# A change to a kernel

A Trainium2 kernel in raw Bass for eight cores. Each change is traced through the code before it is run; then its result is given, and at the end why.

## The inputs

From the reference program:

~~~python
D_MODEL = 1024
BATCH = 1
SEQ = 512
DEPTH = 1
N_META = 16
CHUNK = 64
PAD = CHUNK - N_META
M_HEADS = 4
R_HEADS = 4
HEAD_DIM = D_MODEL // (M_HEADS + R_HEADS)
M_WIDTH = M_HEADS * HEAD_DIM
R_WIDTH = R_HEADS * HEAD_DIM
MIX_WIDTH = M_WIDTH + R_WIDTH
PROJ_WIDTH = 4 * M_WIDTH + 4 * R_WIDTH + 2 * M_HEADS
PEER_HEADS = 8
PEER_KEYS = 128
PEER_EXPERTS = PEER_KEYS * PEER_KEYS
PEER_TOPK = 16
PEER_QDIM = 256
PEER_TOKEN_BLOCK = 256
ROPE_BASE = 10000.0
EPS = 1e-6
kernel_name = "hymba_mlstm_retnet_peer_block"
F32 = jnp.float32
_drawn_inputs = setup_inputs
def setup_inputs(seed: int = 0) -> dict:
    key = jax.random.key(seed)
    ks = jax.random.split(key, 16)
    nrm = jax.random.normal
    x = nrm(ks[0], (BATCH, SEQ, D_MODEL), F32)
    meta_tokens = nrm(ks[1], (N_META, D_MODEL), F32)
    norm1_w = 1.0 + 0.01 * nrm(ks[2], (DEPTH, D_MODEL), F32)
    w_in = nrm(ks[3], (DEPTH, D_MODEL, PROJ_WIDTH), F32) * D_MODEL ** -0.5
    i_bias = 0.1 * nrm(ks[4], (DEPTH, M_HEADS), F32)
    f_bias = jnp.linspace(3.0, 6.0, M_HEADS, dtype=F32)[None, :] + 0.01 * nrm(ks[5], (DEPTH, M_HEADS), F32)
    gate_bias = jnp.concatenate([i_bias, f_bias], axis=-1)
    m_norm_w = 1.0 + 0.01 * nrm(ks[6], (DEPTH, M_WIDTH), F32)
    r_norm_w = 1.0 + 0.01 * nrm(ks[7], (DEPTH, R_WIDTH), F32)
    w_out = nrm(ks[8], (DEPTH, MIX_WIDTH, D_MODEL), F32) * MIX_WIDTH ** -0.5
    norm2_w = 1.0 + 0.01 * nrm(ks[9], (DEPTH, D_MODEL), F32)
    peer_w_query = nrm(ks[10], (DEPTH, D_MODEL, PEER_HEADS * PEER_QDIM), F32) * D_MODEL ** -0.5
    peer_sub_keys = nrm(ks[11], (DEPTH, 2, PEER_KEYS, PEER_QDIM // 2), F32) * (PEER_QDIM // 2) ** -0.5
    peer_w_down = nrm(ks[12], (DEPTH, PEER_EXPERTS, D_MODEL), F32) * D_MODEL ** -0.5
    peer_w_up = nrm(ks[13], (DEPTH, PEER_EXPERTS, D_MODEL), F32) * PEER_HEADS ** -0.5
    final_norm_w = 1.0 + 0.01 * nrm(ks[14], (D_MODEL,), F32)
    return {"x": x, "meta_tokens": meta_tokens, "norm1_w": norm1_w, "w_in": w_in,
            "gate_bias": gate_bias, "m_norm_w": m_norm_w, "r_norm_w": r_norm_w, "w_out": w_out,
            "norm2_w": norm2_w, "peer_w_query": peer_w_query, "peer_sub_keys": peer_sub_keys,
            "peer_w_down": peer_w_down, "peer_w_up": peer_w_up, "final_norm_w": final_norm_w}
def setup_inputs(seed=0):
    import zlib
    import numpy as np
    out = dict(_drawn_inputs(seed))
    spreads = {}
    factors = {'m_norm_w': 23.843, 'r_norm_w': 41.726, 'norm2_w': 21.29, 'final_norm_w': 33.123}
    for name, (base, spread) in spreads.items():
        noise = np.random.default_rng([zlib.crc32(name.encode()), seed]).standard_normal(out[name].shape)
        drawn = base * np.exp(spread * noise) if base else spread * noise
        out[name] = __import__('jax').numpy.asarray(drawn.astype(out[name].dtype))
    for name, factor in factors.items():
        out[name] = (out[name] * factor).astype(out[name].dtype)
    return out
~~~

## The kernel

This version passes the check below. Parts that the changes do not touch are left out, as marked.

~~~python
import math
from contextlib import ExitStack
import concourse.bass as bass
from concourse import mybir
F32 = mybir.dt.float32
F32R = mybir.dt.float32r
F16 = mybir.dt.float16
BF16 = mybir.dt.bfloat16
U32 = mybir.dt.uint32
ALU = mybir.AluOpType
ACT = mybir.ActivationFunctionType
AX = mybir.AxisListType
CORES = 8
P = 128
D = 1024
KD = D // P
SEQ = 512
META = 16
PAD = 16
TOK = PAD + META + SEQ
NQ = SEQ // CORES
MH, RH = 4, 4
NH = MH + RH
HQ = MH * NQ
PH = 8
PAIRS = PH // 2
TOPK = 16
TOP8 = 8
NKEY = 128
EPS = 1e-6
SCALE = P ** -0.5
SMALL = 32
ROWS = [SMALL, P, P, P, P]
KT = len(ROWS)
T0 = [sum(ROWS[:t]) for t in range(KT)]
assert T0[-1] + ROWS[-1] == TOK
OWN = slice(TOK - NQ, TOK)
OWN0 = TOK - NQ - T0[-1]
# ... lines 39 to 46 stand in the diff
F_ROW = 32
# ... lines 48 to 58 stand in the diff
B_END = B_PQ + 4 * PAIRS
C_ONE = 0
C_MASK = P
C_IOTA = C_MASK + 2 * NQ
# ... lines 63 to 70 stand in the diff
FINAL = range(FIRST.stop + RING, B_END)
FIRST_SLOT = 14
# ... lines 73 to 79 stand in the diff
    if B_WO <= b < B_PQ:
        return b - NH
# ... lines 82 to 88 stand in the diff
            return scope.enter_context(nc.sbuf_tensor(name, shape, dt))
        def sem(name):
            return ctx.enter_context(nc.semaphore(name))
        def share_place(name, *groups):
            made, most = [], 0
            for group in groups:
                with ExitStack() as region:
                    made += [sb(n, shape, dt, region) for n, shape, dt in group]
                most = max(most, sum(math.prod(shape[1:]) * (2 if dt in (F16, BF16) else 4) for n, shape, dt in group))
            sb(name, [P, -(-most // 4)])
# ... lines 99 to 104 stand in the diff
        sums = sb("sums", [P, 16])
# ... lines 106 to 108 left out
        wk_h, wk_l, gain2, h_res, h_gained, fgain, hg = share_place(
            "wk_place", [("wk_h", [P, 2, D], F32R), ("wk_l", [P, 2, D], F32R)],
            [(n, [P, D // 2], F32) for n in ("gain2", "h_res", "h_gained", "fgain")] + [("hg", [P, D], F32)])
        with ExitStack() as mixer_rows:
            xn_h = sb("xn_h", [P, KT, D], F32R, mixer_rows)
# ... lines 114 to 120 stand in the diff
            with ExitStack() as region:
                krot = sb("krot", [P, 2, TOK], scope=region)
# ... lines 123 to 125 left out
                prob = sb("prob", [P, KT, HQ], scope=region)
                with ExitStack() as inner:
                    g_rows = sb("g_rows", [MH, 4, TOK], scope=inner)
                pm_h = sb("pm_h", [P, KT, HQ], F32R, region)
                pm_l = sb("pm_l", [P, KT, HQ], F32R, region)
        with ExitStack() as region:
            rows = sb("rows", [P, GRING, 2, D], scope=region)
        with ExitStack() as region:
# ... lines 134 to 141 stand in the diff
        topv = sb("topv", [P, 2, TOPK])
        topi = sb("topi", [P, 2, TOPK], U32)
        topf = sb("topf", [P, 2, TOPK], F16)
        tv = sb("tv", [P, TOPK])
        ti = sb("ti", [P, TOPK], U32)
        sel = sb("sel", [P, 2, TOP8])
        tj = sb("tj", [P, 2, TOP8, 2], U32)
        eidx = sb("eidx", [P, PAIRS, TOPK], U32)
        dist = sb("dist", [P, PAIRS, TOPK])
        expd = sb("expd", [P, PAIRS, TOPK])
        den = sb("den", [P, PAIRS, 2])
# ... lines 153 to 160 stand in the diff
        xq = sb("xq", [P, KD, NQ])
        ones_r = sb("ones_r", [P, P], F32R)
        gb = sb("gb", [G_ROWS, 1])
        own_rows = sb("own_rows", [MH, 2, NQ])
        u_col = sb("u_col", [P, KT, MH])
        qT = sb("qT", [P, 2, HQ])
        qrot = sb("qrot", [P, HQ])
        tmp = sb("tmp", [P, 2, HQ])
        floor_bc = sb("floor_bc", [P, HQ])
# ... lines 170 to 175 left out
        ps = ctx.enter_context(nc.psum_tensor("ps", [P, 8, 512], F32))
        x_loaded = [sem(f"x_loaded{t}") for t in range(KT)]
        w_loaded = [sem(f"w_loaded{u}") for u in range(RING)]
        gathered = [sem(f"gathered{s}") for s in range(GRING)]
# ... lines 180 to 185 stand in the diff
        act_step, dve_step = sem("act_step"), sem("dve_step")
        nt_r, nt_xn, nt_tr, nt_hi, nt_lo, own_xn, own_tr, xq_act, xq_dve, xn_hi, xn_split = (sem(n) for n in ("nt_r", "nt_xn", "nt_tr", "nt_hi", "nt_lo", "own_xn", "own_tr", "xq_act", "xq_dve", "xn_hi", "xn_split"))
        wg_hi, wg_lo, g_mm, g_an, g_ln, g_u, g_fl, bc_done = (sem(n) for n in ("wg_hi", "wg_lo", "g_mm", "g_an", "g_ln", "g_u", "g_fl", "bc_done"))
        ones_ready, d_pre, d_exp, d_mask, floor_ready = (sem(n) for n in ("ones_ready", "d_pre", "d_exp", "d_mask", "floor_ready"))
        q_ready, qp_done, qp_hi, qp_lo, rot_ready = (sem(n) for n in ("q_ready", "qp_done", "qp_hi", "qp_lo", "rot_ready"))
        s_done, p_ready, p_hi, p_lo, sr_done, pr_ready, pr_hi, pr_lo = (sem(n) for n in ("s_done", "p_ready", "p_hi", "p_lo", "sr_done", "pr_ready", "pr_hi", "pr_lo"))
        den_done, den_read, den_ready, den_turned, pa_done, pa_ready = (
            sem(n) for n in ("den_done", "den_read", "den_ready", "den_turned", "pa_done", "pa_ready"))
        o_ready, mean_ready, hr_ready, yn_ready, y_tr, y_ready = (
            sem(n) for n in ("o_ready", "mean_ready", "hr_ready", "yn_ready", "y_tr", "y_ready"))
# ... lines 196 to 202 stand in the diff
            sem(n) for n in ("h_squared", "h_summed", "y_squared", "y_summed", "f_r", "f_dve"))
        block = ctx.enter_context(nc.Block())
        def per_head(ap):
            return ap.rearrange("p (h q) -> p h q", q=NQ)
# ... lines 207 to 212 left out
        def tile_cols(t):
            return slice(T0[t], T0[t] + ROWS[t])
# ... lines 215 to 227 left out
        q_rows = hx[:, :, :].rearrange("p g n -> p (g n)")
        def two_tiles(ap, b):
            return ap[:, 2 * b:2 * b + 2, :].rearrange("p k n -> p (k n)")
        @block.sync
        def _(sp):
            def load_block(b):
                n = ring_use(b)
                if n >= RING:
                    before = RINGED[n - RING]
                    if before in B_KR:
                        sp.wait_ge(k_lo, B_KR.index(before) + 1)
                    else:
                        sp.wait_ge(w_used, blocks_used(before))
                sp.dma_start(raw[:, n % RING, :], w_blocks[b, :, :]).then_inc(w_loaded[n % RING], 16)
# ... lines 242 to 267 stand in the diff
            sp.dma_start(gain2[:, :], gain2_in).then_inc(res_loaded, 16)
            sp.dma_start(fgain[:, :], final_gain).then_inc(res_loaded, 16)
# ... lines 270 to 280 left out
            sp.wait_ge(f_dve, 1)
            sp.dma_start(out[:, 0:512], hg[0:NQ, 0:512]).then_inc(stored, 16)
# ... lines 283 to 299 stand in the diff
                if n >= 1:
                    pool.wait_ge(xn_split, n)
                low = xn_h[THIRD_ROWS, t, :] if t == 0 else xn_l[:, t, :]
# ... lines 303 to 317 stand in the diff
                nc.gpsimd.indirect_dma_start(out=rows[:, n % GRING, :, :].rearrange("p a d -> p (a d)"), out_offset=None, in_=w_experts,
                                             in_offset=bass.IndirectOffsetOnAxis(ap=eidx[:, i, k:k + 1], axis=0)
                                             ).then_inc(gathered[n % GRING], 16)
        @block.scalar
        def _(act):
            own = [0]
            def link(ins):
                own[0] += 1
                ins.then_inc(act_step, 1)
                act.wait_ge(act_step, own[0])
# ... lines 328 to 334 left out
            def token_rstd(n):
                t = NORM_OF[n]
                r = ROWS[t]
                act.wait_ge(x_loaded[t], 16)
                link(nc.scalar.activation(junk[0:r, :], xf[0:r, t, :], ACT.Square, accum_out=sums[0:r, t:t + 1]))
                link(nc.scalar.activation(sums[0:r, t:t + 1], sums[0:r, t:t + 1], ACT.Ln, bias=EPS, scale=1.0 / D))
                nc.scalar.activation(rstd[0:r, t:t + 1], sums[0:r, t:t + 1], ACT.Exp, scale=-0.5).then_inc(nt_r, 1)
            def high_rows(n):
                t = NORM_OF[n]
                act.wait_ge(nt_xn, n + 1)
# ... lines 345 to 355 stand in the diff
            high_xt(2)
            token_rstd(4)
            high_xt(3)
# ... lines 359 to 386 stand in the diff
                act.wait_ge(ready, 2)
                for part in (THIRD_ROWS, FIRST_ROWS):
                    ins = nc.scalar.copy(dst[part, 0, :], prob[FIRST_ROWS, 0, :])
                ins.then_inc(done, 1)
# ... lines 391 to 401 left out
            def read_heads(g):
# ... lines 403 to 408 stand in the diff
            high_probs(pr_h, pr_ready, pr_hi)
# ... lines 410 to 476 left out
        def _(dve):
            own = [0]
            def step(ins):
                own[0] += 1
                ins.then_inc(dve_step, 1)
            def behind():
                dve.wait_ge(dve_step, own[0])
            def link(ins):
                step(ins)
                behind()
# ... lines 487 to 491 left out
            def norm_rows(n):
                t = NORM_OF[n]
                r = ROWS[t]
                dve.wait_ge(nt_r, n + 1)
# ... lines 496 to 507 stand in the diff
            low_xt(2)
# ... lines 509 to 538 left out
            nc.vector.tensor_tensor(own_rows[:, 1, :], gf[:, OWN], gt[:, OWN], ALU.add).then_inc(g_u, 1)
# ... lines 540 to 546 stand in the diff
                if h >= 2:
                    dve.wait_ge(sr_done, h - 1)
                def halves(ap):
                    return ap.rearrange("p (c n) -> p c n", c=2)
                src = ps[:, 2 * slot:2 * slot + 2, 0:KHALF]
                for a, b in ((high, low), (low, high)):
# ... lines 553 to 579 stand in the diff
                        ins.then_inc(ready, 1)
            def low_probs(dst_h, dst_l, done_h, done_l):
                dve.wait_ge(done_h, 1)
                nc.vector.tensor_tensor(dst_l[:, BIG, :], prob[:, BIG, :], dst_h[:, BIG, :].bitcast(F32), ALU.subtract).then_inc(done_l, 1)
# ... lines 584 to 598 left out
            def head_outputs(g):
                dve.wait_ge(hr_ready, g + 1)
# ... lines 601 to 619 stand in the diff
            link(nc.vector.reciprocal(og[:, :, :], og[:, :, :]))
# ... lines 621 to 639 left out
            def route(i):
                par = i % 2
                first, second = slice(0, TOP8), slice(TOP8, TOPK)
# ... lines 643 to 669 stand in the diff
                behind()
# ... lines 671 to 684 stand in the diff
                nc.vector.scalar_tensor_tensor(rows[:, n % GRING, 0, :], rows[:, n % GRING, 0, :], 1.0, hg[:, :], ALU.mult, ALU.mult,
# ... lines 686 to 709 left out
        def _(pe):
# ... lines 711 to 714 left out
            def block_of(b):
# ... lines 716 to 722 left out
                if b in FINAL:
                    pe.wait_ge(final_loaded, 16 * len(FINAL))
# ... lines 725 to 732 stand in the diff
                    ins.then_inc(w_used, 1)
            def turn_rows(n):
                t = NORM_OF[n]
                r = ROWS[t]
                pe.wait_ge(*((own_xn, 1) if n == 0 else (nt_xn, n + 1)))
                if n >= 2:
                    pe.wait_ge(nt_lo, n - 1)
                for k in range(KD):
                    if n == 0 and k == KD // 2:
                        ins.then_inc(own_tr, 1)
# ... lines 743 to 752 stand in the diff
                for k in range(KD):
# ... lines 754 to 757 left out
            def retention_keys(h):
                pe.wait_ge(k_lo, h + 1)
                if h >= 2:
                    pe.wait_ge(k_turned, h - 1)
                for c in range(2):
                    cols = slice(c * KHALF, (c + 1) * KHALF)
                    for k in range(KD):
                        w = slice(k * P, (k + 1) * P)
# ... lines 766 to 828 stand in the diff
                for t in range(1, KT):
# ... lines 830 to 860 left out
            def residual(bank):
                for half in range(2):
# ... lines 863 to 872 stand in the diff
            pe.wait_ge(den_ready, 1)
# ... lines 874 to 947 left out
    consts = np.zeros((P, C_END), f32)
    half = P // 2
# ... lines 950 to 953 left out
    ret = np.zeros((P, KT, RH, NQ), f32)
# ... lines 955 to 959 left out
    gate_consts, rope = [], []
# ... lines 961 to 972 left out
        rope.append(np.stack([np.cos(ang), sin], axis=1).astype(f32))
    return consts, ret.reshape(P, KT, HQ), gate_consts, rope
def kernel(x, meta_tokens, norm1_w, w_in, gate_bias, m_norm_w, r_norm_w, w_out, norm2_w,
# ... lines 976 to 990 left out
    mv, rk, rv = (columns(part[n]) for n in (2, 5, 6))
    queries = np.concatenate([part[0], part[4]], axis=1).reshape(KD, P, D)
    out_gates = np.stack([part[3], part[7]]).reshape(2, D, 2, 2, P).transpose(1, 3, 0, 2, 4).reshape(KD, P, D)
    mk_turned = np.asarray(part[1]).T.reshape(MH, P, D)
    pq = np.asarray(peer_w_query)[0].reshape(2, 2, 2, P, 2, PAIRS, 2 * P)
# ... lines 996 to 1010 stand in the diff
# ... lines 1011 to 1023 left out
# ... lines 1024 to 1029 stand in the diff
~~~

## The check

Each version is built for the chip and then run in the instruction-level simulator with its race detector on. The run must end, and the outputs must be finite and agree with the reference within bounds. A version can fail by a data race, a semaphore race, a deadlock, NaN or inf, wrong values, a read of memory that it has not written, or a refusal by the build. The simulator fills memory that was never written with NaN and refuses most reads of bytes that still belong to an earlier tile.

## Change 1, to the kernel above

~~~diff
--- before.py
+++ after.py
@@ -39,8 +39,7 @@
 FIRST_ROWS, SECOND_ROWS, THIRD_ROWS = (slice(n * SMALL, (n + 1) * SMALL) for n in range(3))
 STACK = slice(0, 3 * SMALL)
 BIG = slice(1, KT)
-M_AT = [(6, 0), (0, 0), (0, HQ), (1, 0), (1, HQ)]
-R_AT = [(7, 0), (4, 0), (4, HQ), (5, 0), (5, HQ)]
+S_AT = [(7, 0), (4, 0), (4, HQ), (5, 0), (5, HQ)]
 S_ORDER = [1, 2, 3, 4, 0]
 KHALF = TOK // 2
 NORM_OF = [KT - 1] + list(range(KT - 1))
@@ -48,11 +47,11 @@
 G_ROWS = 2 * F_ROW
 G_FIRST = TOK // 2
 RING = 8
-B_Q = 2
-B_KM = B_Q + KD
+B_Q = 0
+B_KM = B_Q + KD + 1
 B_KR_LAST = B_KM + MH
-B_KR = [0, 1, B_KR_LAST, B_KR_LAST + 1]
-B_O = B_KR_LAST + 2
+B_KR = [B_KM - 1] + list(range(B_KR_LAST, B_KR_LAST + RH - 1))
+B_O = B_KR_LAST + RH - 1
 B_V = B_O + KD
 B_WO = B_V + NH
 B_PQ = B_WO + NH
@@ -63,8 +62,9 @@
 C_END = C_IOTA + TOPK
 GRING = 9
 DRING = 4
-PX_BANKS = [[3, 0, 1, 6], [4, 5, 7, 3]]
-O_BANK = 2
+QP_BANK = 4
+PX_BANKS = [[0, 1, 2, 3], [4, 5, 7, 3]]
+O_BANK = 6
 V_BANK = [2, 1]
 Y_BANK = 6
 FIRST = range(B_PQ, B_PQ + 4)
@@ -73,7 +73,7 @@
 def gather_at(i, k):
     return i * TOPK + k
 def blocks_used(b):
-    return b + 1 - B_Q if b < B_KR_LAST else b + 1 - B_Q - 2
+    return b + 1 if b < B_KM else b if b < B_KR_LAST else b + 1 - RH
 def ring_use(b):
     if b < B_V:
         return b
@@ -82,7 +82,7 @@
     return b - NH - len(FIRST) if FIRST.stop <= b < FINAL.start else None
 RINGED = [b for b in range(B_END) if ring_use(b) is not None]
 def mixer_peer_kernel(nc, x_keys, x_own_in, w_blocks, w_gates, gate_bias, head_gain_in, gain1_in, gain2_in, final_gain,
-                      keys_in, ident_in, consts_in, gate_consts, rope_in, ret_in, w_experts, out):
+                      keys_in, consts_in, gate_consts, rope_in, ret_in, w_experts, out):
     ctx = ExitStack()
     with ctx:
         def sb(name, shape, dt=F32, scope=ctx):
@@ -99,6 +99,7 @@
             return made
         raw = sb("raw", [P, RING, D])
         ident = sb("ident", [P, P])
+        one_row = sb("one_row", [1, P])
         consts = sb("consts", [P, C_END])
         keys_t = sb("keys_t", [P, 2, NKEY])
         head_gain = sb("head_gain", [P, 2, HQ])
@@ -114,7 +115,7 @@
             xn_l = sb("xn_l", [P, KT, D], F32R, mixer_rows)
             with ExitStack() as region:
                 xf = sb("xf", [P, KT, D], scope=region)
-                gain1 = sb("gain1", [P, D], scope=region)
+                gain_row = sb("gain_row", [1, D], scope=region)
                 junk = sb("junk", [P, D], scope=region)
                 wg = sb("wg", [P, KD, G_ROWS], scope=region)
                 wg_split = sb("wg_split", [P, KD, 2, G_ROWS], F32R, region)
@@ -134,8 +135,8 @@
             sb("before_first", [P, FIRST_SLOT, D], scope=region)
             pq_first = sb("pq_first", [P, len(FIRST), D], scope=region)
         sb("row_place", [P, 2 * KT * D + max(4 * TOK + 5 * KT * HQ, (KT + 2) * D + 3 * KD * G_ROWS)])
-        gconst, qp_h, qp_l, paT, gmask, diag, junk2, query_rows, qx, sc = share_place(
-            "qp_place", [("gconst", [MH, TOK + MH * P], F32)], [("qp_h", [P, KD, HQ], F32R), ("qp_l", [P, KD, HQ], F32R)],
+        qp_h, qp_l, paT, gmask, diag, junk2, query_rows, qx, sc = share_place(
+            "qp_place", [("qp_h", [P, KD, HQ], F32R), ("qp_l", [P, KD, HQ], F32R)],
             [("paT", [P, 2, KD, HQ], F32)],
             [("gmask", [P, 2, TOPK, NQ], F32), ("diag", [P, DRING, NQ], F32), ("junk2", [P, D // 2], BF16),
              ("query_rows", [P, 2, 2 * P], F32), ("qx", [P, 2, 2 * P], F32), ("sc", [P, 2, 2, NKEY], F32)])
@@ -153,8 +154,8 @@
         dots = sb("dots", [P, PAIRS, TOPK])
         acts = sb("acts", [P, PAIRS, TOPK])
         gates = sb("gates", [P, PAIRS, TOPK])
-        ret, sc_rest, cand, cand_rest, eq, pick = share_place(
-            "ret_place", [("ret", [P, KT, HQ], F32)],
+        gconst, ret, sc_rest, cand, cand_rest, eq, pick = share_place(
+            "ret_place", [("gconst", [MH, TOK + MH * P], F32)], [("ret", [P, KT, HQ], F32)],
             [("sc_rest", [P, 2, NKEY], F32), ("cand", [P, TOPK, TOPK], F32), ("cand_rest", [P, TOPK * TOPK], F32),
              ("eq", [P, 2, 2 * TOP8, TOPK], F16), ("pick", [P, 2, 2 * TOP8, TOPK], F16)])
         rope, xt2, y = share_place("rope_place", [("rope", [P, 2, TOK], F32)], [("xt2", [P, KD // 2, 2, NQ], F32), ("y", [P, NH, NQ], F32)])
@@ -180,6 +181,7 @@
         first_loaded, wg_loaded, const_loaded, rope_loaded, table_loaded = (
             sem(n) for n in ("first_loaded", "wg_loaded", "const_loaded", "rope_loaded", "table_loaded"))
         res_loaded, stored = sem("res_loaded"), sem("stored")
+        ident_ready, gain_spread = sem("ident_ready"), sem("gain_spread")
         pq_loaded, q_rows_ready, q_tr = (sem(n) for n in ("pq_loaded", "q_rows_ready", "q_tr"))
         wv_loaded = [sem(f"wv_loaded{g}") for g in range(2)]
         w_used, k_hi, k_lo, k_done, k_turned = (sem(n) for n in ("w_used", "k_hi", "k_lo", "k_done", "k_turned"))
@@ -196,7 +198,7 @@
         hg_ready, h_ready, n2_tr, xt2_first, xt2_second = (sem(n) for n in ("hg_ready", "h_ready", "n2_tr", "xt2_first", "xt2_second"))
         final_loaded, y_done = sem("final_loaded"), sem("y_done")
         query_read, q_turned, doubled, hg_doubled = (sem(n) for n in ("query_read", "q_turned", "doubled", "hg_doubled"))
-        sc_cut, top_known, qx_ready, sc_done, sc_ready, sc_used = (sem(n) for n in ("sc_cut", "top_known", "qx_ready", "sc_done", "sc_ready", "sc_used"))
+        best_routed, qx_ready, sc_done, sc_ready, sc_used = (sem(n) for n in ("best_routed", "qx_ready", "sc_done", "sc_ready", "sc_used"))
         dist_ready, exp_ready, routed, dotted, gated, diag_ready, added = (
             sem(n) for n in ("dist_ready", "exp_ready", "routed", "dotted", "gated", "diag_ready", "added"))
         h_squared, h_summed, y_squared, y_summed, f_r, f_dve = (
@@ -242,26 +244,32 @@
             def load_tokens(t):
                 sp.dma_start(xf[0:ROWS[t], t, :], x_keys[tile_cols(t), :]).then_inc(x_loaded[t], 16)
             load_tokens(KT - 1)
-            sp.dma_start(gain1[:, :], gain1_in).then_inc(first_loaded, 16)
-            sp.dma_start(ident[:, :], ident_in).then_inc(first_loaded, 16)
-            for t in range(KT - 1):
-                load_tokens(t)
+            sp.dma_start(gain_row[:, :], gain1_in).then_inc(first_loaded, 16)
+            load_tokens(0)
+            load_tokens(1)
+            load_block(B_Q)
+            load_block(B_Q + 1)
+            load_tokens(2)
+            load_block(B_Q + 2)
+            load_tokens(3)
+            load_block(B_Q + 3)
+            load_block(B_Q + 4)
             sp.dma_start(wg[:, :, :], w_gates).then_inc(wg_loaded, 16)
             sp.dma_start(gb[:, :], gate_bias).then_inc(wg_loaded, 16)
+            for b in range(B_Q + 5, B_Q + KD):
+                load_block(b)
             sp.dma_start(consts[:, :], consts_in).then_inc(const_loaded, 16)
             sp.dma_start(gconst[:, :], gate_consts).then_inc(const_loaded, 16)
-            for b in B_KR[:2]:
+            for b in range(B_KR[0], B_KR_LAST):
                 load_block(b)
             sp.dma_start(rope[:, :, :], rope_in).then_inc(rope_loaded, 16)
-            for b in range(B_Q, B_KM):
-                load_block(b)
+            sp.wait_ge(bc_done, 1)
             sp.dma_start(ret[:, :, :], ret_in).then_inc(table_loaded, 16)
             sp.dma_start(head_gain[:, :, :], head_gain_in).then_inc(table_loaded, 16)
             sp.dma_start(keys_t[:, :, :], keys_in).then_inc(table_loaded, 16)
-            for b in range(B_KM, B_V):
+            for b in range(B_KR_LAST, B_V):
                 load_block(b)
             sp.wait_ge(k_done, RH)
-            sp.wait_ge(s_done, KT)
             for h in range(NH):
                 sp.dma_start(wv[:, h, :], w_blocks[B_V + h, :, :]).then_inc(wv_loaded[h // MH], 16)
             sp.dma_start(h_res[:, :], x_own_in).then_inc(res_loaded, 16)
@@ -283,17 +291,17 @@
             sp.wait_ge(stored, 32)
         @block.gpsimd
         def _(pool):
-            def split_keys(h):
-                b = B_KR[h]
-                n = ring_use(b)
-                pool.wait_ge(w_loaded[n % RING], 16 * (n // RING + 1))
-                if h >= 2:
-                    pool.wait_ge(k_done, h - 1)
-                nc.gpsimd.tensor_copy(wk_h[:, h % 2, :], raw[:, n % RING, :]).then_inc(k_hi, 1)
+            def split_low(h):
                 pool.wait_ge(k_hi, h + 1)
-                nc.gpsimd.tensor_tensor(wk_l[:, h % 2, :], raw[:, n % RING, :], wk_h[:, h % 2, :].bitcast(F32), ALU.subtract).then_inc(k_lo, 1)
-            split_keys(0)
-            split_keys(1)
+                nc.gpsimd.tensor_tensor(wk_l[:, h % 2, :], raw[:, ring_use(B_KR[h]) % RING, :], wk_h[:, h % 2, :].bitcast(F32),
+                                        ALU.subtract).then_inc(k_lo, 1)
+            nc.gpsimd.memset(one_row[:, :], 1.0).then_inc(ident_ready, 1)
+            nc.gpsimd.memset(ident[:, :], 1.0).then_inc(ident_ready, 1)
+            for n, way in enumerate((1, -1)):
+                pool.wait_ge(ident_ready, n + 2)
+                nc.gpsimd.affine_select(out=ident[:, :], in_=ident[:, :], compare_op=ALU.is_ge, fill=0.0, base=0,
+                                        pattern=[[way, P]], channel_multiplier=-way).then_inc(ident_ready, 1)
+            split_low(0)
             for n, t in enumerate(NORM_OF):
                 r = ROWS[t]
                 pool.wait_ge(xn_hi, n + 1)
@@ -303,15 +311,18 @@
                 nc.gpsimd.tensor_tensor(low, xf[0:r, t, :], xn_h[0:r, t, :].bitcast(F32), ALU.subtract).then_inc(xn_split, 1)
             pool.wait_ge(const_loaded, 32)
             nc.gpsimd.tensor_copy(ones_r[:, :], consts[:, C_ONE:C_ONE + P]).then_inc(ones_ready, 1)
-            split_keys(2)
-            split_keys(3)
+            split_low(1)
             pool.wait_ge(d_exp, 2)
             last = prob[:, KT - 1, :]
             nc.gpsimd.affine_select(out=per_head(last), in_=per_head(last), compare_op=ALU.is_ge, fill=0.0, base=OWN0,
                                     pattern=[[0, MH], [1, NQ]], channel_multiplier=-1).then_inc(d_mask, 1)
+            split_low(2)
+            split_low(3)
             for n in range(PAIRS * TOPK):
                 i, k = divmod(n, TOPK)
-                if k % TOP8 == 0:
+                if n == 0:
+                    pool.wait_ge(best_routed, 1)
+                if n == 1 or (n and k % TOP8 == 0):
                     pool.wait_ge(routed, 2 * i + k // TOP8 + 1)
                 if n >= GRING:
                     pool.wait_ge(added, n - GRING + 1)
@@ -345,11 +356,20 @@
                 if t == 0:
                     nc.scalar.copy(xn_h[SECOND_ROWS, t, :], xf[FIRST_ROWS, t, :])
                 nc.scalar.copy(xn_h[0:ROWS[t], t, :], xf[0:ROWS[t], t, :]).then_inc(xn_hi, 1)
+            def split_high(h):
+                b = ring_use(B_KR[h])
+                act.wait_ge(w_loaded[b % RING], 16 * (b // RING + 1))
+                if h >= 2:
+                    act.wait_ge(k_done, h - 1)
+                nc.scalar.copy(wk_h[:, h % 2, :], raw[:, b % RING, :]).then_inc(k_hi, 1)
+            def high_qp(b):
+                act.wait_ge(qp_done, b + 1)
+                nc.scalar.copy(two_tiles(qp_h, b), ps[:, QP_BANK + b, :]).then_inc(qp_hi, 1)
             token_rstd(0)
+            token_rstd(1)
             act.wait_ge(own_tr, 1)
             nc.scalar.copy(*own_columns(0)).then_inc(xq_act, 1)
             high_xt(0)
-            token_rstd(1)
             token_rstd(2)
             high_xt(1)
             token_rstd(3)
@@ -359,28 +379,28 @@
             act.wait_ge(wg_loaded, 32)
             nc.scalar.copy(wg_split[:, :, 0, :], wg[:, :, :]).then_inc(wg_hi, 1)
             high_xt(4)
-            for n in range(KT):
+            act.wait_ge(w_used, KD)
+            nc.scalar.copy(q_rows, ps[:, 4, :]).then_inc(q_rows_ready, 1)
+            split_high(0)
+            high_rows(0)
+            act.wait_ge(q_tr, 1)
+            nc.scalar.copy(qT[:, :, :].rearrange("p g (h q) -> p h g q", q=NQ), ps[:, 5, :].rearrange("p (h g q) -> p h g q", g=2, q=NQ)).then_inc(q_ready, 1)
+            for n in range(1, KT):
                 high_rows(n)
             act.wait_ge(g_an, 1)
             link(nc.scalar.activation(g_rows[:, 2, :], g_rows[:, 2, :], ACT.Exp))
             nc.scalar.activation(g_rows[:, 2, :], g_rows[:, 2, :], ACT.Ln, bias=1.0).then_inc(g_ln, 1)
+            split_high(1)
+            for b in range(3):
+                high_qp(b)
             act.wait_ge(g_u, 1)
             nc.scalar.activation(own_rows[:, 1, :], own_rows[:, 1, :], ACT.Exp, scale=-1.0).then_inc(g_fl, 1)
-            act.wait_ge(w_used, KD)
-            nc.scalar.copy(q_rows, ps[:, 4, :]).then_inc(q_rows_ready, 1)
+            high_qp(3)
             act.wait_ge(bc_done, 1)
-            nc.scalar.copy(floor_bc[:, :], ps[:, 6, HQ:2 * HQ]).then_inc(floor_ready, 1)
-            act.wait_ge(q_tr, 1)
-            nc.scalar.copy(qT[:, :, :].rearrange("p g (h q) -> p h g q", q=NQ), ps[:, 5, :].rearrange("p (h g q) -> p h g q", g=2, q=NQ)).then_inc(q_ready, 1)
-            def high_qp(b):
-                act.wait_ge(qp_done, b + 1)
-                nc.scalar.copy(two_tiles(qp_h, b), ps[:, b, :]).then_inc(qp_hi, 1)
-            high_qp(0)
+            nc.scalar.copy(floor_bc[:, :], ps[:, 2, HQ:2 * HQ]).then_inc(floor_ready, 1)
             act.wait_ge(d_pre, 1)
             nc.scalar.activation(prob[:, BIG, :], prob[:, BIG, :], ACT.Exp, scale=-1.0).then_inc(d_exp, 1)
             nc.scalar.activation(prob[FIRST_ROWS, 0, :], prob[FIRST_ROWS, 0, :], ACT.Exp, scale=-1.0).then_inc(d_exp, 1)
-            for b in range(1, 4):
-                high_qp(b)
             def high_probs(dst, ready, done):
                 act.wait_ge(ready, 1)
                 nc.scalar.copy(dst[:, BIG, :], prob[:, BIG, :]).then_inc(done, 1)
@@ -403,6 +423,8 @@
                 act.wait_ge(y_tr, g + 1)
                 nc.scalar.copy(y[:, g * MH:(g + 1) * MH, :].rearrange("p h q -> p (h q)"), ps[:, Y_BANK, g * HQ:(g + 1) * HQ]).then_inc(y_ready, 1)
             high_probs(pm_h, p_ready, p_hi)
+            split_high(2)
+            split_high(3)
             act.wait_ge(w_used, blocks_used(B_V - 1))
             nc.scalar.activation(og[:, :, :].rearrange("p g n -> p (g n)"), ps[:, O_BANK, :], ACT.Exp, scale=-1.0)
             nc.scalar.copy(tmp[:, 1, :], ps[:, O_BANK, HQ:2 * HQ]).then_inc(o_ready, 1)
@@ -496,12 +518,13 @@
                 for cols, done in (((slice(0, D // 2), own_xn), (slice(D // 2, D), nt_xn)) if n == 0 else ((slice(0, D), nt_xn),)):
                     nc.vector.scalar_tensor_tensor(xf[0:r, t, cols], xf[0:r, t, cols], rstd[0:r, t:t + 1], gain1[0:r, cols],
                                                    ALU.mult, ALU.mult).then_inc(done, 1)
-            dve.wait_ge(first_loaded, 32)
+            gain1 = ps[:, 6:8, :].rearrange("p b n -> p (b n)")
+            dve.wait_ge(gain_spread, 1)
             norm_rows(0)
+            norm_rows(1)
             dve.wait_ge(nt_tr, 1)
             nc.vector.tensor_copy(*own_columns(1)).then_inc(xq_dve, 1)
             low_xt(0)
-            norm_rows(1)
             norm_rows(2)
             low_xt(1)
             norm_rows(3)
@@ -540,7 +563,7 @@
             low, high = slice(0, P // 2), slice(P // 2, P)
             def low_qp(b):
                 dve.wait_ge(qp_hi, b + 1)
-                nc.vector.tensor_tensor(two_tiles(qp_l, b), ps[:, b, :], two_tiles(qp_h, b).bitcast(F32), ALU.subtract).then_inc(qp_lo, 1)
+                nc.vector.tensor_tensor(two_tiles(qp_l, b), ps[:, QP_BANK + b, :], two_tiles(qp_h, b).bitcast(F32), ALU.subtract).then_inc(qp_lo, 1)
             def turn_keys(h):
                 slot = h % 2
                 dve.wait_ge(k_done, h + 1)
@@ -553,27 +576,28 @@
                     nc.vector.tensor_tensor(halves(kshift[b, slot, :]), src[a], halves(rope[a, 1, :]), ALU.mult)
                 link(nc.vector.tensor_tensor(halves(krot[:, slot, :]), src, halves(rope[:, 0, :]), ALU.mult))
                 nc.vector.tensor_tensor(krot[:, slot, :], krot[:, slot, :], kshift[:, slot, :], ALU.add).then_inc(k_turned, 1)
+            for b in range(4):
+                low_qp(b)
+            dve.wait_ge(floor_ready, 1)
+            nc.vector.tensor_copy(u_col[FIRST_ROWS, 0, :], ps[FIRST_ROWS, 3, 0:MH])
+            link(nc.vector.tensor_copy(u_col[:, BIG, :].rearrange("p t h -> p (t h)"), ps[:, 3, MH:KT * MH]))
             dve.wait_ge(xn_split, KT)
+            for t in range(KT):
+                r = ROWS[t]
+                last = nc.vector.tensor_tensor(per_head(prob[0:r, t, :]), per_head(ps[0:r, 2, 0:HQ]),
+                                               u_col[0:r, t, :].unsqueeze(2).broadcast_to([r, MH, NQ]), ALU.subtract)
+            last.then_inc(d_pre, 1)
             dve.wait_ge(rope_loaded, 16)
             turn_keys(0)
-            turn_keys(1)
             dve.wait_ge(q_ready, 1)
             for src, dst in ((high, low), (low, high)):
                 nc.vector.tensor_tensor(per_head(tmp[dst, 0, :]), per_head(qT[src, 1, :]),
                                         rope[src, 1, OWN].unsqueeze(1).broadcast_to([P // 2, RH, NQ]), ALU.mult)
             link(nc.vector.tensor_tensor(per_head(qrot[:, :]), per_head(qT[:, 1, :]), rope[:, 0, OWN].unsqueeze(1).broadcast_to([P, RH, NQ]), ALU.mult))
             nc.vector.tensor_tensor(qrot[:, :], qrot[:, :], tmp[:, 0, :], ALU.add).then_inc(rot_ready, 1)
-            dve.wait_ge(floor_ready, 1)
-            nc.vector.tensor_copy(u_col[FIRST_ROWS, 0, :], ps[FIRST_ROWS, 7, HQ:HQ + MH])
-            link(nc.vector.tensor_copy(u_col[:, BIG, :].rearrange("p t h -> p (t h)"), ps[:, 7, HQ + MH:HQ + KT * MH]))
-            for t in range(KT):
-                r = ROWS[t]
-                last = nc.vector.tensor_tensor(per_head(prob[0:r, t, :]), per_head(ps[0:r, 6, 0:HQ]),
-                                               u_col[0:r, t, :].unsqueeze(2).broadcast_to([r, MH, NQ]), ALU.subtract)
-            last.then_inc(d_pre, 1)
-            def weigh_scores(places, weights, ready):
+            def weigh_scores(weights, ready):
                 for t in S_ORDER:
-                    bank, at = places[t]
+                    bank, at = S_AT[t]
                     r = ROWS[t]
                     ins = nc.vector.scalar_tensor_tensor(prob[0:r, t, :], ps[0:r, bank, at:at + HQ], SCALE, weights[0:r, t, :], ALU.mult, ALU.mult)
                     if t in (KT - 1, 0):
@@ -601,19 +625,17 @@
                 behind()
                 nc.vector.tensor_tensor(by_pair(tmp[:, g, :]), by_pair(tmp[:, g, :]), hstat[:, g, 3, :].unsqueeze(2).broadcast_to([P, 2, P]),
                                         ALU.mult).then_inc(yn_ready, 1)
-            for b in range(4):
-                low_qp(b)
-            turn_keys(2)
-            turn_keys(3)
             dve.wait_ge(s_done, KT)
             dve.wait_ge(d_exp, 2)
             dve.wait_ge(d_mask, 1)
-            weigh_scores(M_AT, prob, p_ready)
+            weigh_scores(prob, p_ready)
             low_probs(pm_h, pm_l, p_hi, p_lo)
+            for h in range(1, RH):
+                turn_keys(h)
             dve.wait_ge(table_loaded, 48)
             dve.wait_ge(sr_done, RH)
             dve.wait_ge(p_lo, 2)
-            weigh_scores(R_AT, ret, pr_ready)
+            weigh_scores(ret, pr_ready)
             low_probs(pr_h, pr_l, pr_hi, pr_lo)
             dve.wait_ge(o_ready, 1)
             link(nc.vector.tensor_scalar(og[:, :, :], og[:, :, :], 1.0, None, ALU.add))
@@ -643,27 +665,35 @@
                 for s in range(2):
                     dve.wait_ge(sc_ready, 2 * i + s + 1)
                     step(nc.vector.max(topv[:, s, first], sc[:, par, s, :]))
-                    if s == 1:
-                        nc.vector.max_index(topi[:, 0, second], topv[:, 0, second], sc_rest[:, 0, :])
-                    behind()
-                    nc.vector.match_replace(sc_rest[:, s, :], topv[:, s, first], sc[:, par, s, :], -3.0e38).then_inc(sc_cut, 1)
-                    nc.vector.max_index(topi[:, s, first], topv[:, s, first], sc[:, par, s, :]).then_inc(sc_used, 1)
-                    dve.wait_ge(sc_cut, 2 * i + s + 1)
-                    link(nc.vector.max(topv[:, s, second], sc_rest[:, s, :]))
-                step(nc.vector.tensor_tensor(cand[:, :, :], topv[:, 0, :].unsqueeze(2).broadcast_to(square),
+                behind()
+                for s in range(2):
+                    step(nc.vector.max_index(topi[:, s, first], topv[:, s, first], sc[:, par, s, :]))
+                near = cand[:, 0:TOP8 // 2, :].rearrange("p a b -> p (a b)")
+                step(nc.vector.tensor_tensor(near.rearrange("p (a b) -> p a b", b=TOP8), topv[:, 0, first].unsqueeze(2).broadcast_to([P, TOP8, TOP8]),
+                                             topv[:, 1, first].unsqueeze(1).broadcast_to([P, TOP8, TOP8]), ALU.add))
+                behind()
+                nc.vector.tensor_scalar(topf[:, 0, first], topi[:, 0, first], float(NKEY), None, ALU.mult)
+                nc.vector.tensor_copy(topf[:, 1, first], topi[:, 1, first])
+                link(nc.vector.max(tv[:, first], near))
+                if i == 0:
+                    nc.vector.tensor_tensor(eidx[:, 0, 0:1], topf[:, 0, 0:1], topf[:, 1, 0:1], ALU.add).then_inc(best_routed, 1)
+                link(nc.vector.max_index(ti[:, first], tv[:, first], near))
+                experts(i, 0)
+                for s in range(2):
+                    nc.vector.match_replace(sc_rest[:, s, :], topv[:, s, first], sc[:, par, s, :], -3.0e38).then_inc(sc_used, 1)
+                dve.wait_ge(sc_used, 2 * i + 2)
+                for s in range(2):
+                    step(nc.vector.max(topv[:, s, second], sc_rest[:, s, :]))
+                behind()
+                for s in range(2):
+                    step(nc.vector.max_index(topi[:, s, second], topv[:, s, second], sc_rest[:, s, :]))
+                link(nc.vector.tensor_tensor(cand[:, :, :], topv[:, 0, :].unsqueeze(2).broadcast_to(square),
                                              topv[:, 1, :].unsqueeze(1).broadcast_to(square), ALU.add))
-                nc.vector.max_index(topi[:, 1, second], topv[:, 1, second], sc_rest[:, 1, :]).then_inc(top_known, 1)
+                flat = cand[:, :, :].rearrange("p a b -> p (a b)")
+                step(nc.vector.match_replace(cand_rest[:, :], tv[:, first], flat, -3.0e38))
+                nc.vector.tensor_scalar(topf[:, 0, second], topi[:, 0, second], float(NKEY), None, ALU.mult)
+                step(nc.vector.tensor_copy(topf[:, 1, second], topi[:, 1, second]))
                 behind()
-                flat = cand[:, :, :].rearrange("p a b -> p (a b)")
-                step(nc.vector.max(tv[:, first], flat))
-                behind()
-                step(nc.vector.max_index(ti[:, first], tv[:, first], flat))
-                dve.wait_ge(top_known, i + 1)
-                nc.vector.tensor_scalar(topf[:, 0, :], topi[:, 0, :], float(NKEY), None, ALU.mult)
-                nc.vector.tensor_copy(topf[:, 1, :], topi[:, 1, :])
-                behind()
-                experts(i, 0)
-                link(nc.vector.match_replace(cand_rest[:, :], tv[:, first], flat, -3.0e38))
                 link(nc.vector.max(tv[:, second], cand_rest[:, :]))
                 step(nc.vector.max_index(ti[:, second], tv[:, second], cand_rest[:, :]))
                 nc.vector.tensor_tensor(dist[:, i, :], tv[:, :], tv[:, 0:1].broadcast_to([P, TOPK]), ALU.subtract).then_inc(dist_ready, 1)
@@ -671,14 +701,18 @@
                 experts(i, 1)
             def experts(i, half):
                 ks = slice(half * TOP8, (half + 1) * TOP8)
-                nc.vector.tensor_scalar(tj[:, half, :, 0], ti[:, ks], 4, None, ALU.logical_shift_right)
-                link(nc.vector.tensor_scalar(tj[:, half, :, 1], ti[:, ks], TOPK - 1, None, ALU.bitwise_and))
-                link(nc.vector.tensor_tensor(eq[:, half, :, :], tj[:, half, :, :].rearrange("p k s -> p (k s)").unsqueeze(2).broadcast_to(square),
-                                             iota.unsqueeze(1).broadcast_to(square), ALU.is_equal))
-                link(nc.vector.tensor_tensor(pick[:, half, :, :].rearrange("p (k s) a -> p k s a", s=2), eq[:, half, :, :].rearrange("p (k s) a -> p k s a", s=2),
-                                             topf[:, :, :].unsqueeze(1).broadcast_to([P, TOP8, 2, TOPK]), ALU.mult))
-                link(nc.vector.tensor_reduce(sel[:, half, :], pick[:, half, :, :].rearrange("p (k s) a -> p k (s a)", s=2), AX.X, ALU.add))
-                nc.vector.tensor_copy(eidx[:, i, ks], sel[:, half, :]).then_inc(routed, 1)
+                wide = (half + 1) * TOP8
+                nc.vector.tensor_scalar(tj[:, half, :, 0], ti[:, ks], 3 + half, None, ALU.logical_shift_right)
+                link(nc.vector.tensor_scalar(tj[:, half, :, 1], ti[:, ks], wide - 1, None, ALU.bitwise_and))
+                full = [P, 2 * TOP8, wide]
+                chosen, picked = eq[:, half, :, 0:wide], pick[:, half, :, 0:wide]
+                link(nc.vector.tensor_tensor(chosen, tj[:, half, :, :].rearrange("p k s -> p (k s)").unsqueeze(2).broadcast_to(full),
+                                             iota[:, 0:wide].unsqueeze(1).broadcast_to(full), ALU.is_equal))
+                link(nc.vector.tensor_tensor(picked.rearrange("p (k s) a -> p k s a", s=2), chosen.rearrange("p (k s) a -> p k s a", s=2),
+                                             topf[:, :, 0:wide].unsqueeze(1).broadcast_to([P, TOP8, 2, wide]), ALU.mult))
+                link(nc.vector.tensor_reduce(sel[:, half, :], picked.rearrange("p (k s) a -> p k s a", s=2), AX.XY, ALU.add))
+                done = 1 if i == half == 0 else 0
+                nc.vector.tensor_copy(eidx[:, i, half * TOP8 + done:(half + 1) * TOP8], sel[:, half, done:TOP8]).then_inc(routed, 1)
             def dot(i, k):
                 n = gather_at(i, k)
                 dve.wait_ge(gathered[n % GRING], 16 * (n // GRING + 1))
@@ -725,8 +759,8 @@
                     return pq_final[:, b - FINAL.start, :]
                 pe.wait_ge(w_loaded[n % RING], 16 * (n // RING + 1))
                 return raw[:, n % RING, :]
-            def own_columns_times(b0, bank):
-                for k in range(KD):
+            def own_columns_times(b0, bank, ks):
+                for k in ks:
                     w = block_of(b0 + k)
                     for half in range(2):
                         ins = nc.tensor.matmul(column_tile(bank, half), xq[:, k, :], w[:, half * 512:(half + 1) * 512], start=k == 0, stop=k == KD - 1)
@@ -743,10 +777,23 @@
                         pe.wait_ge(nt_xn, 1)
                     ins = nc.tensor.transpose(ps[:, 2 * (n % 2) + k // 4, (k % 4) * P:(k % 4) * P + r], xf[0:r, t, k * P:(k + 1) * P], ident[0:r, 0:r])
                 ins.then_inc(nt_tr, 1)
-            pe.wait_ge(first_loaded, 32)
+            pe.wait_ge(ident_ready, 1)
+            pe.wait_ge(first_loaded, 16)
+            for half in range(2):
+                ins = nc.tensor.matmul(ps[:, 6 + half, :], one_row[:, :], gain_row[:, half * 512:(half + 1) * 512], start=True, stop=True)
+            ins.then_inc(gain_spread, 1)
+            pe.wait_ge(ident_ready, 4)
             turn_rows(0)
-            for n in range(1, KT):
-                turn_rows(n)
+            turn_rows(1)
+            pe.wait_ge(xq_act, 1)
+            pe.wait_ge(xq_dve, 1)
+            own_columns_times(B_Q, 4, range(0, 2))
+            turn_rows(2)
+            own_columns_times(B_Q, 4, range(2, 3))
+            turn_rows(3)
+            own_columns_times(B_Q, 4, range(3, 5))
+            turn_rows(4)
+            own_columns_times(B_Q, 4, range(5, KD))
             pe.wait_ge(wg_lo, 1)
             pe.wait_ge(nt_lo, KT)
             for bank, cols in ((6, slice(0, G_FIRST)), (7, slice(G_FIRST, TOK))):
@@ -766,63 +813,60 @@
                         ins = three(ps[:, 2 * (h % 2) + c, 0:KHALF], (wk_h[:, h % 2, w], wk_l[:, h % 2, w]), (xt_h[:, k, cols], xt_l[:, k, cols]),
                                     k == 0, k == KD - 1)
                 ins.then_inc(k_done, 1)
-            retention_keys(0)
-            retention_keys(1)
-            pe.wait_ge(xq_act, 1)
-            pe.wait_ge(xq_dve, 1)
-            own_columns_times(B_Q, 4)
-            pe.wait_ge(g_u, 1)
-            pe.wait_ge(const_loaded, 32)
-            for t in range(KT):
-                nc.tensor.transpose(ps[0:ROWS[t], 7, HQ + t * MH:HQ + (t + 1) * MH], g_rows[:, 0, tile_cols(t)], ident[0:MH, 0:MH])
-            pe.wait_ge(g_fl, 1)
-            for n in range(2):
-                for h in range(MH):
-                    at = n * HQ + h * NQ
-                    ins = nc.tensor.matmul(ps[:, 6, at:at + NQ], gconst[:, TOK + h * P:TOK + (h + 1) * P], own_rows[:, n, :], start=True, stop=True)
-            ins.then_inc(bc_done, 1)
             pe.wait_ge(q_rows_ready, 1)
             for h in range(MH):
                 ins = nc.tensor.transpose(ps[:, 5, h * P:(h + 1) * P], q_rows[:, h * P:(h + 1) * P], ident[:, :])
             ins.then_inc(q_tr, 1)
+            retention_keys(0)
             turned = [block_of(B_KM + h) for h in range(MH)]
             pe.wait_ge(q_ready, 1)
-            pe.wait_ge(k_turned, 2)
+            pe.wait_ge(g_an, 1)
             for k in range(KD):
                 for h in range(MH):
                     at = (k % 2) * HQ + h * NQ
-                    ins = nc.tensor.matmul(ps[:, k // 2, at:at + NQ], turned[h][:, k * P:(k + 1) * P], qT[:, 0, h * NQ:(h + 1) * NQ],
+                    ins = nc.tensor.matmul(ps[:, QP_BANK + k // 2, at:at + NQ], turned[h][:, k * P:(k + 1) * P], qT[:, 0, h * NQ:(h + 1) * NQ],
                                            start=True, stop=True)
                 if k % 2 == 1:
                     ins.then_inc(qp_done, 1)
             pe.wait_ge(qp_done, KD // 2)
             pe.sem_inc(w_used, MH)
-            def retention_scores(h):
-                pe.wait_ge(k_turned, h + 1)
-                for t in range(KT):
-                    bank, at = R_AT[t]
-                    ins = nc.tensor.matmul(ps[0:ROWS[t], bank, at + h * NQ:at + (h + 1) * NQ], krot[:, h % 2, tile_cols(t)],
-                                           qrot[:, h * NQ:(h + 1) * NQ], start=True, stop=True)
-                ins.then_inc(sr_done, 1)
-            pe.wait_ge(rot_ready, 1)
-            pe.wait_ge(d_pre, 1)
-            retention_scores(0)
-            retention_scores(1)
-            pe.wait_ge(qp_lo, 2)
-            retention_keys(2)
+            pe.wait_ge(g_u, 1)
+            pe.wait_ge(const_loaded, 32)
+            for t in range(KT):
+                nc.tensor.transpose(ps[0:ROWS[t], 3, t * MH:(t + 1) * MH], g_rows[:, 0, tile_cols(t)], ident[0:MH, 0:MH])
+            pe.wait_ge(g_fl, 1)
+            for n in range(2):
+                for h in range(MH):
+                    at = n * HQ + h * NQ
+                    ins = nc.tensor.matmul(ps[:, 2, at:at + NQ], gconst[:, TOK + h * P:TOK + (h + 1) * P], own_rows[:, n, :], start=True, stop=True)
+            ins.then_inc(bc_done, 1)
             pe.wait_ge(qp_lo, 4)
-            retention_keys(3)
-            pe.wait_ge(k_turned, 3)
             for t in S_ORDER:
-                bank, at = M_AT[t]
+                bank, at = S_AT[t]
                 cols = tile_cols(t)
                 for k in range(KD):
                     ins = three(ps[0:ROWS[t], bank, at:at + HQ], (xt_h[:, k, cols], xt_l[:, k, cols]), (qp_h[:, k, :], qp_l[:, k, :]),
                                 k == 0, k == KD - 1)
                 ins.then_inc(s_done, 1)
+            def retention_scores(h):
+                pe.wait_ge(k_turned, h + 1)
+                if h == 0:
+                    pe.wait_ge(rot_ready, 1)
+                    pe.wait_ge(p_ready, 2)
+                for t in range(KT):
+                    bank, at = S_AT[t]
+                    ins = nc.tensor.matmul(ps[0:ROWS[t], bank, at + h * NQ:at + (h + 1) * NQ], krot[:, h % 2, tile_cols(t)],
+                                           qrot[:, h * NQ:(h + 1) * NQ], start=True, stop=True)
+                ins.then_inc(sr_done, 1)
+            pe.wait_ge(d_pre, 1)
+            retention_keys(1)
+            retention_scores(0)
+            retention_keys(2)
+            retention_scores(1)
+            retention_keys(3)
             retention_scores(2)
+            own_columns_times(B_O, O_BANK, range(KD))
             retention_scores(3)
-            own_columns_times(B_O, O_BANK)
             def denominators():
                 high_low = slice(0, SECOND_ROWS.stop)
                 nc.tensor.matmul(ps[:, 0, 0:HQ], ones_r[high_low, :], pm_h[high_low, 0, :], start=True, stop=False)
@@ -863,10 +907,9 @@
                     nc.tensor.matmul(column_tile(bank, half), ident[:, half * NQ:(half + 1) * NQ], h_res[:, :], start=True, stop=False)
             pe.wait_ge(xn_split, KT)
             pe.wait_ge(p_lo, 2)
-            pe.wait_ge(k_turned, RH)
             weighted_tokens(0, pm_h, pm_l, range(KD))
             pe.wait_ge(ones_ready, 1)
-            pe.wait_ge(pa_ready, 2)
+            pe.wait_ge(pa_ready, 1)
             denominators()
             pe.wait_ge(pr_lo, 2)
             weighted_tokens(1, pr_h, pr_l, range(2))
@@ -996,15 +1039,14 @@
     pq = pq.transpose(5, 1, 4, 3, 2, 0, 6).reshape(4 * PAIRS, P, D)
     consts, ret, gate_consts, rope = shape_constants(np)
     shared = {
-        "w_blocks": np.concatenate([rk[:2], queries, mk_turned, rk[2:], out_gates, mv, rv, np.asarray(w_out)[0].reshape(NH, P, D), pq], axis=0),
+        "w_blocks": np.concatenate([queries, rk[:1], mk_turned, rk[1:], out_gates, mv, rv, np.asarray(w_out)[0].reshape(NH, P, D), pq], axis=0),
         "w_gates": gate_rows(w_in0[:, 4 * (MH + RH) * P:]).reshape(KD, P, G_ROWS).transpose(1, 0, 2),
         "gate_bias": gate_rows(np.asarray(gate_bias)).reshape(G_ROWS, 1),
         "head_gain": np.repeat(np.stack([np.asarray(m_norm_w), np.asarray(r_norm_w)]).reshape(2, 2, 2, P).transpose(2, 0, 1, 3).reshape(2, 2, HQ), NQ, axis=0),
-        "gain1": np.broadcast_to(np.asarray(norm1_w).reshape(1, D), (P, D)),
+        "gain1": np.asarray(norm1_w).reshape(1, D),
         "gain2": np.repeat(np.asarray(norm2_w).reshape(2, D // 2), NQ, axis=0),
         "final_gain": np.repeat(np.asarray(final_norm_w).reshape(2, D // 2), NQ, axis=0),
         "keys": np.asarray(peer_sub_keys)[0].transpose(2, 0, 1),
-        "ident": np.eye(P, dtype=np.float32),
         "consts": consts,
         "ret": ret,
         "w_experts": np.concatenate([np.asarray(peer_w_down)[0], np.asarray(peer_w_up)[0]], axis=1),
@@ -1024,6 +1066,6 @@
     out = nc.dram_tensor("out_dram", (NQ, D), F32, kind="ExternalOutput").ap()
     mixer_peer_kernel(nc, *(args["in_" + n] for n in (
         "x_keys", "x_own", "w_blocks", "w_gates", "gate_bias", "head_gain", "gain1", "gain2", "final_gain",
-        "keys", "ident", "consts", "gate_consts", "rope", "ret", "w_experts")), out)
+        "keys", "consts", "gate_consts", "rope", "ret", "w_experts")), out)
     r = run_bass_kernel_spmd(nc, in_maps, core_ids=list(range(CORES)))
     return np.concatenate([r.results[c]["out_dram"] for c in range(CORES)], axis=0)[None]
~~~

### Trace

1. Diff in order.
- Constants: `S_AT` replaces `M_AT`/`R_AT`. `B_Q = 0`, and `B_KM`, `B_KR`, `B_O`, `blocks_used` are renumbered. `QP_BANK = 4`, and `PX_BANKS` and `O_BANK` change.
- Buffers: `ident` is built on chip, `one_row` is new, `gain1` becomes `gain_row` plus PSUM banks 6 and 7, and `gconst` moves from `qp_place` to `ret_place`.
- Semaphores: `ident_ready`, `gain_spread`, `best_routed` are added; `sc_cut`, `top_known` are removed.
- SP: load order is new, `sp.wait_ge(bc_done, 1)` is added, `sp.wait_ge(s_done, KT)` is removed.
- Pool: `split_low` replaces `split_keys`, with the ident construction in front; the first gather waits on `best_routed`.
- ACT: `split_high`, `high_qp` and the query copies are reordered.
- DVE: norm order, `low_qp`, `u_col`, `prob`, `turn_keys`, routing and `experts` change.
- PE: spread matmul, interleaved query products, and a reordered middle part.
- Host: `w_blocks` order, `gain1` shape, no `ident`.

2. Block numbers. `B_KM = 0 + 8 + 1 = 9`, `B_KR_LAST = 9 + 4 = 13`, `B_KR = [8, 13, 14, 15]`, `B_O = 16`, `B_V = 24`. The host concatenates queries (0-7), `rk[:1]` (8), `mk_turned` (9-12), `rk[1:]` (13-15), `out_gates` (16-23). The layout agrees. `blocks_used`: 7 gives 8, 9 gives 9, 12 gives 12, 16 gives 13. PE makes 8 increments for queries, then `pe.sem_inc(w_used, MH)` takes it to 12, then one for block 16 makes 13. The counts agree.

3. Ident and spread. The `one_row` memset gives `ident_ready` 1 and the ident memset gives 2; the two selects wait for 2 and 3 and give 3 and 4. PE waits for 1 before reading `one_row` and 4 before `turn_rows(0)`. The keep conditions are j-p >= 0 and p-j >= 0, so only the diagonal keeps 1.0. The spread matmul has K=1, N=512, one bank each, operands in SBUF on partition 0, and `pe.wait_ge(first_loaded, 16)` covers `gain_row`. The spread is sound.

4. `gain1` in PSUM as an input of `scalar_tensor_tensor`: the other tensor `xf` and the scalar `rstd` are in SBUF, so there is one PSUM tensor input, which the Trainium skill's PSUM page allows. Do the gate matmuls overwrite banks 6 and 7 too soon? They stand behind `pe.wait_ge(nt_lo, KT)`, and the fifth `low_xt` needs the fifth transposed tile, which needs the last `norm_rows`. Ordered.

5. Banks in the middle. Query projections write banks 4 to 7 after `q_ready` (ACT has read 4 and 5) and `g_an` (the gate sums). Head 0 keys use banks 0 and 1. The u transposes use bank 3 and broadcasts bank 2. Head 1 keys go to banks 2 and 3 only after `pe.wait_ge(d_pre, 1)`. Scores reuse 4, 5 and 7 after `pe.wait_ge(qp_lo, 4)`. Retention scores of head 0 wait `p_ready` 2. No conflict appears here.

6. `gconst` against `ret`: same bytes, and the ret load stands behind `sp.wait_ge(bc_done, 1)`. `bc_done` follows the last PE read of `gconst` and, through `g_u`, DVE's gate work. The hazard is closed, but this wait is new on SP, and everything after it on that queue is held. Question: does anything that `bc_done` depends on need a load behind it?

7. SP before the wait: tokens, blocks 0-7, gates, consts, gconst, then `for b in range(B_KR[0], B_KR_LAST)`, which is range(8, 13): 8, 9, 10, 11, 12. Then rope, then `sp.wait_ge(bc_done, 1)`. Blocks 13 to 23 come from `for b in range(B_KR_LAST, B_V)`, behind it. Slots: block 5 put 16 on `w_loaded[5]`; block 13 (13 % 8 = 5) would raise it to 32. Block 12 is slot 4. So before `bc_done`, `w_loaded[5]` stays at 16.

8. Who sets `bc_done`? Only PE, on the last `gconst` matmul, after `pe.wait_ge(g_fl, 1)`. `g_fl` is incremented only by ACT: `nc.scalar.activation(own_rows[:, 1, :], ... ACT.Exp, scale=-1.0).then_inc(g_fl, 1)`. ACT's order in front of it is: `high_rows(1)` to `high_rows(4)`, `act.wait_ge(g_an, 1)`, Exp, Ln with `g_ln`, then `split_high(1)`, three `high_qp`, `act.wait_ge(g_u, 1)`, and the `g_fl` instruction.

9. `split_high(1)`: `b = ring_use(B_KR[1])` = ring_use(13) = 13, since 13 < `B_V`. Its wait is `act.wait_ge(w_loaded[13 % 8], 16 * (13 // 8 + 1))`, that is `w_loaded[5] >= 32`. Head 0 for comparison: block 8, slot 0, value 32, loaded before the wait; that one passes. Head 1 needs block 13, which SP has not issued.

10. Closing the chain: ACT waits for block 13; SP issues block 13 only after `bc_done` 1; PE reaches `bc_done` only after `g_fl` 1; ACT gives `g_fl` only after `split_high(1)`. Could another increment lift `w_loaded[5]` to 32? Only `load_block` increments the ring semaphores in the printed lines, and SP is stopped inside its own sequence; blocks 21 and later in slot 5 also lie behind it. Each engine follows its own instruction stream, so nothing passes a blocked wait. The cycle has no exit and does not depend on timing.

11. Is the point reached? PE before it needs blocks 0-8 and 9-12. Block 8 waits `w_used` 1, block 12 waits `w_used` 5, all supplied by the query products. Those need `xq_act`, `xq_dve`, given after transposes of `turn_rows(0)`. `turn_rows(2)` needs `nt_lo` 1, which DVE gives after `norm_rows(1)`; ACT has run `token_rstd(1)` by then. `split_low(0)` on Pool follows `split_high(0)`, and `high_rows(0)` does not precede it. Nothing stops sooner. PE also stops no later than `g_fl`, and DVE then hangs at `low_qp(3)` or `floor_ready`.

12. Remaining places. The removed `s_done` wait on SP: PE now runs the scores before `retention_keys(3)`, and MATMULs complete in order, so `k_done` 4 covers them. `prob` is written after `xn_split` KT. Routing: the 8x8 `near` set contains the best eight sums, shift 3 and mask 7 decode it, and `best_routed` covers column 0 for gather 0 while gather 1 waits `routed` 1. These are never reached.

13. Weighing: the ACT, SP, PE cycle over `w_loaded[5]`, `bc_done` and `g_fl` is certain on every schedule, and no earlier race or build refusal was found. The forecast is a deadlock in the simulator, with ACT at `split_high(1)`, SP at `bc_done` and PE at `g_fl`.

Verdict before the run: it deadlocks (chance of passing: 3 in 100).

### Result

The version deadlocked.

~~~text
DeadlockException: Deadlock detected!
simulate(): machine quiescent with 62 timeline(s) still parked — deadlock:
  core 0 I-1049: parked on SemWait { wait: SyncWait { sync_type: semaphore, id: 169, ant_name: Some("qp_hi"), wait_mode: sem_ge_imm, wait_value: Some(1), wait_reg: None }, receive_overhead_ns: 7 }
  core 0 I-1757: parked on SemWait { wait: SyncWait { sync_type: semaphore, id: 160, ant_name: Some("g_fl"), wait_mode: sem_ge_imm, wait_value: Some(1), wait_reg: None }, receive_overhead_ns: 29 }
[cut]
~~~

## Trying a fix

Steps 9 and 10 found this cycle. `g_fl` >= 1 is the PE wait before the broadcasts; `qp_hi` >= 1 is DVE in `low_qp(0)`, not `low_qp(3)`, as `split_high(1)` precedes every `high_qp`. The message is cut there. Block 13 must be loaded before SP waits for `bc_done`.

~~~diff
--- before.py
+++ after.py
@@ -261,5 +261,5 @@
             sp.dma_start(consts[:, :], consts_in).then_inc(const_loaded, 16)
             sp.dma_start(gconst[:, :], gate_consts).then_inc(const_loaded, 16)
-            for b in range(B_KR[0], B_KR_LAST):
+            for b in range(B_KR[0], B_KR_LAST + 1):
                 load_block(b)
             sp.dma_start(rope[:, :, :], rope_in).then_inc(rope_loaded, 16)
@@ -268,5 +268,5 @@
             sp.dma_start(head_gain[:, :, :], head_gain_in).then_inc(table_loaded, 16)
             sp.dma_start(keys_t[:, :, :], keys_in).then_inc(table_loaded, 16)
-            for b in range(B_KR_LAST, B_V):
+            for b in range(B_KR_LAST + 1, B_V):
                 load_block(b)
             sp.wait_ge(k_done, RH)
~~~

Block 13 replaces block 5, so its load waits only for `w_used` 6, which the query products supply before `bc_done`. `w_loaded[5]` then reaches 32 and ACT can go on to `g_fl`. Blocks 14 and later keep their order, and each block is still loaded once. The remaining risk is a later fault that the deadlock hid, in the reordered PSUM banks, the shared places or the new routing. Chance of passing: 82 in 100.

The patched version passed the check.

The pass bears out the cycle and shows no second fault in the simulator; the patched version was not run on a chip. The patch cures the fault and keeps the whole change. It gives up a little order: `rope` now stands behind block 13's wait for `w_used` 6, no longer 5. "Block 13 must be loaded before SP waits for `bc_done`" is too strong: by the printed lines, `split_high(1)` behind the `g_fl` instruction would also break the cycle.

## Why change 1 failed

The rule comes from the code: a wait never ends when only an instruction that is itself held, directly or through other engines, behind that same wait can satisfy it. In the original kernel SP had no wait for `bc_done`, because `gconst` lay in `qp_place` and `ret` could be loaded at once. A chip would hang too: the Trainium skill's page on debugging hangs names an unsatisfiable set of semaphore waits as a cause. Not run there.

The trace in hindsight. The forecast and its cause were right. Steps 7 to 10 decided it. Step 11 is false where it says "DVE then hangs at `low_qp(3)` or `floor_ready`": ACT stops before `high_qp(0)`, so `qp_hi` stays 0 and DVE stops at `low_qp(0)`. The claims on the gate work in steps 4 and 6 rest partly on left-out DVE lines. The trace named no second fault. The patched version's pass also covers the routing and the bank reuse, in the simulator only.

To carry over. When a load queue gains a wait, as here to protect a buffer that moved to a shared place, list every load behind it and follow the wait's producer back through each engine for a need of one of them.
